# A change to a kernel

A Trainium2 kernel in Tile. Each change is traced through the code before it is run; then its result is given, and at the end why.

## The inputs

From the reference program:

~~~python
D_MODEL = 1024
BATCH = 1
SEQ = 1024
DEPTH = 1
DEC_BATCH = 8
DEC_SEQ = 4
PAST_LEN = 1024
PAGE_SIZE = 128
N_HEADS = 8
HEAD_DIM = 64
ATT_WIDTH = N_HEADS * HEAD_DIM
CONV_WIDTH = 512
CONV_K = 31
FFN_HIDDEN = -(-8 * D_MODEL // (3 * 256)) * 256
Q_BLOCK = 128
FORGET_BIAS = 7.0
EPS = 1e-6
NEG_INF = -1e30
Q_OFF = 0
K_OFF = Q_OFF + ATT_WIDTH
V_OFF = K_OFF + ATT_WIDTH
F_OFF = V_OFF + ATT_WIDTH
GLU_OFF = F_OFF + N_HEADS
GA_OFF = GLU_OFF + 2 * CONV_WIDTH
GB_OFF = GA_OFF + D_MODEL
N_IN = GB_OFF + D_MODEL
kernel_name = 'fox_conformer_gated_hybrid_step'
~~~

The reference program's inputs, by name, type and shape:

~~~text
x_prompt: float32 [1, 1024, 1024]
x_sample: float32 [8, 4, 1024]
c_prompt: float32 [1, 1024]
c_sample: float32 [8, 1024]
cache_k: float32 [1, 80, 128, 8, 64]
cache_v: float32 [1, 80, 128, 8, 64]
cache_logf: float32 [1, 80, 128, 8]
state_conv: float32 [1, 8, 30, 512]
page_table: int32 [8, 8]
rms1_g: float32 [1, 1024]
rms2_g: float32 [1, 1024]
w_ada: float32 [1, 1024, 6144]
b_ada: float32 [1, 6144]
w_in: float32 [1, 1024, 4616]
b_in: float32 [1, 4616]
dw_w: float32 [1, 31, 512]
dw_b: float32 [1, 512]
ln_g: float32 [1, 512]
ln_b: float32 [1, 512]
w_pa: float32 [1, 512, 1024]
w_pb: float32 [1, 512, 1024]
b_pb: float32 [1, 1024]
w_o: float32 [1, 1024, 1024]
w_ffn_in: float32 [1, 1024, 5632]
w_ffn_out: float32 [1, 2816, 1024]
final_g: float32 [1024]
~~~

## The kernel

This version passes the check below.

~~~python
from contextlib import ExitStack
import numpy as np
import concourse.bass as bass
import concourse.tile as tile
from concourse import mybir
from concourse._compat import with_exitstack
F32 = mybir.dt.float32
F32R = mybir.dt.float32r
I32 = mybir.dt.int32
AF = mybir.ActivationFunctionType
OP = mybir.AluOpType
PSUM = bass.MemoryType.PSUM
DRAM = bass.MemoryType.DRAM
P = 128
D = 1024
NP = 1024
DB, DT = 8, 4
NS = DB * DT
T = NP + NS
H, HD = 8, 64
CW, KC = 512, 31
KL = KC - 1
FF = 2816
NPG = 8
NPHYS = 80
KD = D // P
HT = FF // P
EPS = 1e-6
NEG = -1e30
TP = 7
CH = ((0, 384), (384, 384), (768, 288))
ONPOOL = ((1, 3, 5, 7), (1, 3, 5, 7), (1, 4, 6))
ENDS = ((656, 400), (0, 400), (400, 256))
UW = KL + NP + DB * (KL + DT)
V_RMS1, V_RMS2, V_FIN, V_BPB = 0, 8, 16, 24
V_DWB, V_LNG, V_LNB = 32, 36, 40
V_BQ, V_BK, V_BA, V_BB, V_BGA, V_BGB = 44, 48, 52, 56, 60, 68
V_ADA, V_DW = 76, 124
V_N = V_DW + 4 * KC
C_ID, C_ONE, C_MASK, C_SEL, C_BT, C_BSEL, C_TJ, C_HM, C_NM, C_BM, C_TR = (
    0, 128, 256, 384, 640, 672, 928, 932, 940, 944, 960)
C_N = 964
def _consts():
    c = np.zeros((P, C_N), np.float32)
    c[:, C_ID:C_ID + P] = np.eye(P)
    c[:, C_ONE:C_ONE + P] = 1.0
    i = np.arange(P)
    c[:, C_MASK:C_MASK + P] = np.where(i[None, :] > i[:, None], -NEG, 0.0)
    hp, bb, h2, t = i // 32, i // 8 % 4, i // 4 % 2, i % 4
    for g in range(2):
        b, h = 4 * g + bb, 2 * hp + h2
        c[b * 8 + h, C_SEL + g * P + i] = 1.0
        for j in range(4):
            c[b * 4 + j, C_BSEL + g * P + i] = 1.0
        c[i, C_BM + g * 8 + b] = 1.0
    r = np.arange(NS)
    c[:NS, C_BT:C_BT + NS] = (r[:, None] // 4 == r[None, :] // 4) & (r[:, None] <= r[None, :])
    c[r, C_TJ + r % 4] = 1.0
    c[i, C_HM + 2 * hp + h2] = 1.0
    c[:, C_NM:C_NM + 4] = np.where(np.arange(4)[None, :] > t[:, None], NEG, 0.0)
    c[i, C_TR + t] = 1.0
    return c
@with_exitstack
def hybrid_step(ctx, tc, xT, cT, vec, bvf, con, stT, ptab, ptabr, kcT, vc, lfc, w_ada, w_in, w_vfa, w_vfb,
                w_pa, w_pb, w_o, w_fi, w_fo, yT, kT, vO, vsO, lfO, ucp, ucs):
    nc = tc.nc
    pe, act, dve, pool, sp = nc.tensor, nc.scalar, nc.vector, nc.gpsimd, nc.sync
    def mkpool(**kw):
        return tc.alloc_tile_pool(reuse_waits="tile", **kw)
    cst = mkpool(name="cst", bufs=1)
    wp = mkpool(name="wp", bufs=1)
    ap = mkpool(name="ap", bufs=1)
    dram = ctx.enter_context(tc.tile_pool(name="dram", bufs=1, space=DRAM))
    psp = ctx.enter_context(tc.tile_pool(name="psp", bufs=1, space=PSUM))
    mm_tags = ["mm"]
    def ps_mm():
        mm_tags.append(mm_tags.pop(0))
        return psp.tile([P, 512], F32, name="mm", tag=mm_tags[-1], bufs=2)
    def ps_s():
        return psp.tile([P, 512], F32, name="pss", tag="S", bufs=2)
    def ps_tr():
        return psp.tile([P, 512], F32, name="ptr", tag="tr", bufs=2)
    st_tags = ["st"]
    def ps_st():
        st_tags.append(st_tags.pop(0))
        return psp.tile([P, 512], F32, name="pst", tag=st_tags[-1], bufs=1)
    def ps_pv():
        return psp.tile([P, 512], F32, name="ppv", tag="pv", bufs=1)
    def ev(pool_, tag, bufs, shape=(P, 384)):
        return pool_.tile(list(shape), F32, name=tag, tag=tag, bufs=bufs)
    C = cst.tile([P, C_N], F32, name="con")
    V = cst.tile([P, V_N], F32, name="vec")
    cTt = cst.tile([P, KD, 32], F32, name="cT")
    mod = cst.tile([P, 48, 9], F32, name="mod")
    gP = cst.tile([P, 2, KD], F32, name="gP")
    gS = cst.tile([P, 2, KD, DB], F32, name="gS")
    ident = C[:, C_ID:C_ID + P]
    ones = C[:, C_ONE:C_ONE + P]
    sm = mkpool(name="sm", bufs=1)
    x0 = mkpool(name="x0", bufs=1)
    xt = []
    sp.dma_start(cTt, cT.rearrange("p (k r) -> p k r", k=KD))
    in_order = tc.keep_in_program_order
    def load_x(c):
        o, n = CH[c]
        t = x0.tile([P, KD, n], F32, name=f"x{c}")
        in_order(sp.dma_start(t, xT[:, KD * o:KD * (o + n)].rearrange("p (k n) -> p k n", k=KD)))
        xt.append(t)
    act.activation(cTt, cTt, AF.Silu)
    wap = mkpool(name="wap", bufs=1, side="right")
    def ada(i, pl, tag, bufs, psum):
        ps = psum()
        for k in range(KD):
            w = pl.tile([P, KD, P], F32, name="wa", tag=tag, bufs=bufs).rearrange("p a b -> p (a b)")
            d = sp.dma_start(w, w_ada[k * P:(k + 1) * P, i * 1024:(i + 1) * 1024])
            if i < 2:
                in_order(d)
            for g in range(4):
                pe.matmul(ps[32 * g:32 * g + 32, :256], cTt[:, k, :], w[:, g * 256:(g + 1) * 256],
                          start=(k == 0), stop=(k == KD - 1))
        s = ev(wp, "gev", 4)
        act.copy(s[:, :256], ps[:, :256])
        pt = psum()
        for q in range(2):
            pe.transpose(pt[:, q * P:(q + 1) * P], s[:, q * P:(q + 1) * P], ident)
        src = pt[:, :256].rearrange("p (q g r) -> p g q r", q=2, g=4)[:, :, :, 0:9]
        b = V[:, V_ADA + i * 8:V_ADA + i * 8 + 8].rearrange("p (g q) -> p g q", g=4)
        dve.tensor_tensor(mod[:, i * 8:(i + 1) * 8, :].rearrange("p (g q) r -> p g q r", g=4),
                          src, b.unsqueeze(3).broadcast_to([P, 4, 2, 9]), OP.add)
    def gains(i, vcol, sc):
        g = V[:, vcol:vcol + KD]
        dve.scalar_tensor_tensor(gP[:, i, :], mod[:, sc:sc + KD, 0], 1.0, g, op0=OP.add, op1=OP.mult)
        dve.scalar_tensor_tensor(gS[:, i, :, :], mod[:, sc:sc + KD, 1:9], 1.0,
                                 g.unsqueeze(2).broadcast_to([P, KD, DB]), op0=OP.add, op1=OP.mult)
    def rstd(s, n, denom):
        nb = -(-n // P)
        nf = n // P
        v = sm.tile([P, 4], F32, name="rv", tag="rv", bufs=2)
        if n % P:
            pool.memset(v, 1.0)
        ps = ps_st()
        for b in range(nb):
            m = min(P, n - b * P)
            pe.matmul(ps[:m, b:b + 1], s[:, b * P:b * P + m], ones[:, 0:1], start=True, stop=True)
        dve.tensor_scalar(v[:, :nf], ps[:, :nf], 1.0 / denom, EPS, OP.mult, OP.add)
        if n % P:
            dve.tensor_scalar(v[:n % P, nf:nb], ps[:n % P, nf:nb], 1.0 / denom, EPS, OP.mult, OP.add)
        v = v[:, :nb]
        y = sm.tile([P, 4], F32, name="ry", tag="ry", bufs=2)[:, :nb]
        t = sm.tile([P, 4], F32, name="rt", tag="rt", bufs=2)[:, :nb]
        dve.tensor_scalar(t.bitcast(I32), v.bitcast(I32), 1, None, OP.logical_shift_right)
        dve.tensor_scalar(y.bitcast(I32), t.bitcast(I32), -1.0, float(0x5F3759DF), OP.mult, OP.add)
        for _ in range(3):
            dve.tensor_tensor(t, y, y, OP.mult)
            dve.scalar_tensor_tensor(t, t, -0.5, v, op0=OP.mult, op1=OP.mult)
            dve.scalar_tensor_tensor(y, t, 1.5, y, op0=OP.add, op1=OP.mult)
        dg = sm.tile([P, 400], F32, name="dg", tag="dg", bufs=1)
        pr = ps_st()
        for b in range(nb):
            m = min(P, n - b * P)
            dve.tensor_scalar(dg[:m, b * P:b * P + m], ident[:m, :m], y[:m, b:b + 1], None, OP.mult)
            pe.matmul(pr[:, b * P:b * P + m], ones[:m, :], dg[:m, b * P:b * P + m], start=True, stop=True)
        return pr
    def sumsq(tiles, n, eng=dve):
        s = sm.tile([P, 400], F32, name="ssum", tag="ssum", bufs=2)
        for i, t in enumerate(tiles):
            if i == 0:
                act.activation(s[:, :n], t, AF.Square)
            else:
                q = ev(sm, "sq", 2, (P, 400))
                act.activation(q[:, :n], t, AF.Square)
                eng.tensor_tensor(s[:, :n], s[:, :n], q[:, :n], OP.add)
        return s
    A = {}
    def act_tiles(c):
        n = CH[c][1]
        return (ap.tile([P, KD, n], F32R, name=f"ah{c}", tag=f"ah{c}", bufs=1),
                ap.tile([P, KD, n], F32R, name=f"al{c}", tag=f"al{c}", bufs=1))
    def modulate(c, x, pr, i, sh, pl, eng):
        o, n = CH[c]
        npr = min(n, NP - o)
        ah, al = A[c] = act_tiles(c)
        for k in range(KD):
            t = ev(pl, "mt", 3)
            dve.scalar_tensor_tensor(t[:, :npr], x[:, k, :npr], gP[:, i, k:k + 1], pr[:, :npr],
                                     op0=OP.mult, op1=OP.mult)
            m = mod[:, sh + k, 0:1]
            if k % 2 and eng is not dve:
                eng.tensor_scalar(t[:, :npr], t[:, :npr], m, None, OP.add)
                act.copy(ah[:, k, :npr], t[:, :npr])
                eng.tensor_tensor(al[:, k, :npr], t[:, :npr], ah[:, k, :npr].bitcast(F32), OP.subtract)
            else:
                act.activation(ah[:, k, :npr], t[:, :npr], AF.Identity, bias=m)
                dve.scalar_tensor_tensor(al[:, k, :npr], t[:, :npr], m, ah[:, k, :npr].bitcast(F32),
                                         op0=OP.add, op1=OP.subtract)
        if n > npr:
            t = ev(pl, "ms", 1, (P, KD, DB, DT))
            tf = t.rearrange("p k b t -> p k (b t)")
            dve.tensor_tensor(t, x[:, :, npr:n].rearrange("p k (b t) -> p k b t", t=DT),
                              gS[:, i, :, :].unsqueeze(3).broadcast_to([P, KD, DB, DT]), OP.mult)
            dve.tensor_tensor(tf, tf, pr[:, npr:n].unsqueeze(1).broadcast_to([P, KD, NS]), OP.mult)
            dve.tensor_tensor(t, t, mod[:, sh:sh + KD, 1:9].unsqueeze(3).broadcast_to([P, KD, DB, DT]),
                              OP.add)
            act.copy(ah[:, :, npr:n], tf)
            dve.tensor_tensor(al[:, :, npr:n], tf, ah[:, :, npr:n].bitcast(F32), OP.subtract)
    def normalise(c):
        n = CH[c][1]
        x = xt[c]
        pr = rstd(sumsq([x[:, k, :] for k in range(KD)], n), n, D)
        for k in range(KD):
            dve.tensor_tensor(x[:, k, :], x[:, k, :], pr[:, :n], OP.mult)
    def scale_normal(c):
        x = xt[c]
        for k in range(KD):
            dve.tensor_scalar(x[:, k, :], x[:, k, :], gP[:, 0, k:k + 1], None, OP.mult)
    def shift_normal(c):
        x = xt[c]
        ah, al = A[c] = act_tiles(c)
        for k in range(KD):
            sh = mod[:, k, 0:1]
            act.activation(ah[:, k, :], x[:, k, :], AF.Identity, bias=sh)
            dve.scalar_tensor_tensor(al[:, k, :], x[:, k, :], sh, ah[:, k, :].bitcast(F32),
                                     op0=OP.add, op1=OP.subtract)
    def split_w(src, nk, eng=dve, pl=wp, tags=("wh", "wl"), bufs=2, q=sp, pinned=False):
        raw = wp.tile([P, KD, P], F32, name="wr", tag="wr", bufs=3)
        wh = pl.tile([P, KD, P], F32R, name="wh", tag=tags[0], bufs=bufs)
        wl = pl.tile([P, KD, P], F32R, name="wl", tag=tags[1], bufs=bufs)
        d = q.dma_start(raw[:, :nk, :], src.rearrange("p (k n) -> p k n", n=P))
        if pinned:
            in_order(d)
        act.copy(wh[:, :nk, :], raw[:, :nk, :])
        eng.tensor_tensor(wl[:, :nk, :], raw[:, :nk, :], wh[:, :nk, :].bitcast(F32), OP.subtract)
        return wh, wl
    def split_ahead(*args, **kw):
        with tc.high_priority():
            return split_w(*args, **kw)
    def mm3(ps, w, k, nk, xh, xl, n):
        wh, wl = w
        pe.matmul(ps[:, :n], wh[:, k, :], xh, start=(k == 0), stop=False)
        pe.matmul(ps[:, :n], wh[:, k, :], xl, start=False, stop=False)
        pe.matmul(ps[:, :n], wl[:, k, :], xh, start=False, stop=(k == nk - 1))
    def gemm(ps, w, xs, nk, n):
        for k in range(nk):
            mm3(ps, w, k, nk, *xs(k), n)
    def gemm_a(w, c, ps=None):
        ps = ps_mm() if ps is None else ps
        ah, al = A[c]
        gemm(ps, w, lambda k: (ah[:, k, :], al[:, k, :]), KD, CH[c][1])
        return ps
    def w_in_tile(i, eng=dve, q=sp):
        return split_ahead(w_in[i], KD, eng, q=q)
    w0p = mkpool(name="w0p", bufs=1)
    load_x(0)
    in_order(sp.dma_start(C[:, :C_MASK], con[:, :C_MASK]))
    in_order(sp.dma_start(V, vec))
    normalise(0)
    ada(1, wap, "wa", 6, ps_tr)
    gains(0, V_RMS1, 8)
    scale_normal(0)
    first = []
    def first_w(i, eng, *where):
        first.append(split_w(w_in[(0, 4, 1, 5)[i]], KD, eng, *where, pinned=True))
    first_w(0, dve, w0p, ("wh0", "wl0"))
    ada(0, wap, "wa", 6, ps_tr)
    first_w(1, dve, w0p, ("wh0", "wl0"))
    wap.release()
    shift_normal(0)
    load_x(1)
    first_w(2, pool)
    first_w(3, pool)
    load_x(2)
    sp.dma_start(C[:, C_MASK:], con[:, C_MASK:])
    for c in (1, 2):
        n = CH[c][1]
        x = xt[c]
        pr = rstd(sumsq([x[:, k, :] for k in range(KD)], n, (dve, pool)[c - 1]), n, D)
        modulate(c, x, pr, 0, 0, w0p, pool)
    qp = None
    qkD = [[[dram.tile([P, NP], F32, name=f"qkD{p}{w}{r}") for r in range(2)] for w in range(2)] for p in range(4)]
    def qk_out(p, what, c, ps):
        o, n = CH[c]
        npr = min(n, NP - o)
        t = ev(wp, "gev", 4)
        hi = qp.tile([P, 384], F32R, name="qkh", tag="qkh", bufs=3)
        lo = qp.tile([P, 384], F32R, name="qkl", tag="qkl", bufs=3)
        if what == 0:
            act.activation(t[:, :n], ps[:, :n], AF.Identity, bias=bq8[:, p:p + 1], scale=HD ** -0.5)
        else:
            act.activation(t[:, :n], ps[:, :n], AF.Identity, bias=V[:, V_BK + p:V_BK + p + 1])
            act.dma_start(kT[p, :, o:o + n], t[:, :n])
        if what == 0:
            act.activation(hi[:, :npr], t[:, :npr], AF.Copy, scale=-1.0)
            dve.scalar_tensor_tensor(lo[:, :npr], t[:, :npr], -1.0, hi[:, :npr].bitcast(F32),
                                     op0=OP.mult, op1=OP.subtract)
        else:
            act.copy(hi[:, :npr], t[:, :npr])
            dve.tensor_tensor(lo[:, :npr], t[:, :npr], hi[:, :npr].bitcast(F32), OP.subtract)
        act.dma_start(qkD[p][what][0][:, o:o + npr], hi[:, :npr].bitcast(F32))
        act.dma_start(qkD[p][what][1][:, o:o + npr], lo[:, :npr].bitcast(F32))
        if c == 2:
            pool.tensor_copy((qs, ks)[what][:, p, :], t[:, n - NS:n])
    qs = cst.tile([P, 4, NS], F32, name="qs")
    ks = cst.tile([P, 4, NS], F32, name="ks")
    bq8 = cst.tile([P, 4], F32, name="bq8")
    dve.tensor_scalar(bq8, V[:, V_BQ:V_BQ + 4], HD ** -0.5, None, OP.mult)
    qp = mkpool(name="qp", bufs=1)
    for c in range(3):
        for i, w in enumerate(first):
            qk_out(i // 2, i % 2, c, gemm_a(w, c))
    qp.release()
    w0p.release()
    x0.release()
    rrp = mkpool(name="rrp", bufs=1, side="right")
    lfp = mkpool(name="lfp", bufs=1, side="right")
    tabr = lfp.tile([DB * NPG, 1], I32, name="tabr")
    sp.dma_start(tabr, ptabr)
    L = lfp.tile([64, NPG, P], F32, name="L")
    Lg = lfp.tile([64, H * P], F32, name="Lg")
    pool.indirect_dma_start(out=Lg, out_offset=None, in_=lfc,
                            in_offset=bass.IndirectOffsetOnAxis(ap=tabr[:, :1], axis=0))
    lfD = dram.tile([DB, NPG, H, P], F32, name="lfD")
    act.dma_start(lfD.rearrange("b j h s -> (b j) (h s)"), Lg)
    for b in range(DB):
        act.dma_start(L[b * H:(b + 1) * H, :, :], lfD[b].rearrange("j h s -> h j s"))
    RR = rrp.tile([64, NP + 1], F32, name="RR")
    pool.memset(RR[:, 0:1], 0.0)
    Lf = L.rearrange("p j s -> p (j s)")
    dve.tensor_tensor_scan(RR[:, 1:], Lf, Lf, 0.0, OP.add, OP.bypass)
    lfp.release()
    big = mkpool(name="big", bufs=1, side="right")
    ap2 = mkpool(name="ap2", bufs=1)
    Vs = ap2.tile([NS, CW], F32, name="Vs")
    lgf = ap2.tile([P, 9, H], F32, name="lgf")
    fz = ap2.tile([P, 9, H], F32, name="fz")
    Cq = ap2.tile([P, 8, H], F32, name="Cq")
    acD = [dram.tile([P, T], F32, name=f"acD{ct}") for ct in range(4)]
    cvD = [dram.tile([P, T], F32, name=f"cvD{ct}") for ct in range(4)]
    oD = [dram.tile([P, T], F32, name=f"oD{p}") for p in range(4)]
    vD = [dram.tile([P, 8, 2, P], F32, name=f"vD{p}") for p in range(4)]
    qp = mkpool(name="qp2", bufs=1)
    for p in range(2, 4):
        for what in range(2):
            w = w_in_tile(4 * what + p)
            for c in range(3):
                qk_out(p, what, c, gemm_a(w, c))
    qp.release()
    gD = {}
    def gate_steps(i, *wq):
        which, j = divmod(i, KD)
        w = w_in_tile(16 + i, *wq)
        for c in range(3):
            n = CH[c][1]
            ps = ps_mm()
            ah, al = A[c]
            for k in range(KD):
                mm3(ps, w, k, KD, ah[:, k, :], al[:, k, :], n)
                if k < KD - 1:
                    yield
            t = ev(wp, "gev", 4)
            vcol = (V_BGA, V_BGB)[which] + j
            act.activation(t[:, :n], ps[:, :n], AF.Identity, bias=V[:, vcol:vcol + 1])
            gD[which, j, c] = dram.tile([P, n], F32, name=f"gD{which}_{j}_{c}")
            act.dma_start(gD[which, j, c], t[:, :n])
            yield
    def gate(i, *wq):
        for _ in gate_steps(i, *wq):
            pass
    def glu(ct):
        u = cvp.tile([P, UW], F32, name="u", tag="u", bufs=2)
        us = u[:, KL + NP:].rearrange("p (b i) -> p b i", b=DB)
        pool.memset(u[:, 0:KL], 0.0)
        sp.dma_start(us[:, :, 0:KL], stT[ct].rearrange("p (b i) -> p b i", b=DB))
        wb = w_in_tile(12 + ct, pool, pool)
        sg = []
        for c in range(3):
            n = CH[c][1]
            ps = gemm_a(wb, c)
            t = ev(cvp, "sg", 4)
            act.activation(t[:, :n], ps[:, :n], AF.Sigmoid, bias=V[:, V_BB + ct:V_BB + ct + 1])
            sg.append(t)
        wa = w_in_tile(8 + ct, pool, pool)
        for c in range(3):
            o, n = CH[c]
            npr = min(n, NP - o)
            ps = gemm_a(wa, c)
            ba = V[:, V_BA + ct:V_BA + ct + 1]
            dve.scalar_tensor_tensor(u[:, KL + o:KL + o + npr], ps[:, :npr], ba, sg[c][:, :npr],
                                     op0=OP.add, op1=OP.mult)
            if n > npr:
                dve.scalar_tensor_tensor(us[:, :, KL:], ps[:, npr:n].rearrange("p (b t) -> p b t", t=DT), ba,
                                         sg[c][:, npr:n].rearrange("p (b t) -> p b t", t=DT),
                                         op0=OP.add, op1=OP.mult)
        act.dma_start(ucp[ct], u[:, NP:NP + KL])
        act.dma_start(ucs[ct].rearrange("p (b i) -> p b i", b=DB), us[:, :, DT:])
        with tc.high_priority(offset=-3000):
            a = cvp.tile([P, T], F32, name="acc", tag="acc", bufs=2)
            b = V[:, V_DWB + ct:V_DWB + ct + 1]
            wv = V[:, V_DW + ct * KC:V_DW + (ct + 1) * KC]
            dve.tensor_scalar(a[:, :NP], u[:, 0:NP], wv[:, 0:1], b, OP.mult, OP.add)
            a2 = cvp.tile([P, NP], F32, name="acc2", tag="acc2", bufs=1)
            for o in (0, 512):
                for j in range(KC - TP, KC):
                    t = a2[:, o:o + 512]
                    if j > KC - TP:
                        t = cvp.tile([P, 512], F32, name="tap", tag="tap", bufs=2)
                    act.activation(t, u[:, j + o:j + o + 512], AF.Copy, scale=wv[:, j:j + 1])
                    if j > KC - TP:
                        pool.tensor_tensor(a2[:, o:o + 512], a2[:, o:o + 512], t, OP.add)
            for j in range(1, KC - TP):
                dve.scalar_tensor_tensor(a[:, :NP], u[:, j:j + NP], wv[:, j:j + 1], a[:, :NP],
                                         op0=OP.mult, op1=OP.add)
            dve.tensor_tensor(a[:, :NP], a[:, :NP], a2, OP.add)
            pr = cvp.tile([P, DB, KC], F32, name="cpr", tag="cpr", bufs=2)
            as_ = a[:, NP:].rearrange("p (b t) -> p b t", t=DT)
            for t in range(DT):
                pool.tensor_tensor(pr, us[:, :, t:t + KC], wv.unsqueeze(1).broadcast_to([P, DB, KC]), OP.mult)
                dve.tensor_reduce(as_[:, :, t], pr, mybir.AxisListType.X, OP.add)
            dve.tensor_scalar(a[:, NP:], a[:, NP:], b, None, OP.add)
        act.dma_start(acD[ct], a)
    vfb = big.tile([P, 520], F32, name="vfb", tag="mrow", bufs=1)
    sp.dma_start(vfb, bvf.broadcast_to([P, 520]))
    pool.memset(fz, 0.0)
    for half, (src, w0, nw) in enumerate(((w_vfa, 0, 256), (w_vfb, 256, 264))):
        raw = big.tile([P, KD, nw], F32, name="vr", tag="big", bufs=4)
        sp.dma_start(raw, src.rearrange("p (k n) -> p k n", k=KD))
        wh = big.tile([P, KD, nw], F32R, name="vh", tag="big", bufs=4)
        wl = big.tile([P, KD, nw], F32R, name="vl", tag="big", bufs=4)
        with tc.high_priority():
            act.copy(wh, raw)
            dve.tensor_tensor(wl, raw, wh.bitcast(F32), OP.subtract)
        for i in range(9):
            c, b = i // 3, i % 3
            m = P if i < 8 else NS
            ah, al = A[c]
            ps = ps_mm()
            for k in range(KD):
                th, tl = ah[:, k, b * P:b * P + m], al[:, k, b * P:b * P + m]
                pe.matmul(ps[:m, :nw], th, wh[:, k, :], start=(k == 0), stop=False)
                pe.matmul(ps[:m, :nw], th, wl[:, k, :], start=False, stop=False)
                pe.matmul(ps[:m, :nw], tl, wh[:, k, :], start=False, stop=(k == KD - 1))
            dst = ev(wp, "gev", 4)[:, :256] if i < 8 else Vs[:, w0:w0 + 256]
            dve.tensor_tensor(dst, ps[:m, :256], vfb[:m, w0:w0 + 256], OP.add)
            if i < 8:
                act.dma_start(vO[:, i * CW + w0:i * CW + w0 + 256], dst)
                vs_ = dst.rearrange("p (a h d) -> p a h d", a=2, h=2)
                vh = big.tile([P, 2, 2, P], F32R, name="vhl", tag="vhl", bufs=2)
                act.copy(vh[:, :, :, 0:HD], vs_)
                dve.tensor_tensor(vh[:, :, :, HD:P], vs_, vh[:, :, :, 0:HD].bitcast(F32), OP.subtract)
                for p in range(2):
                    act.dma_start(vD[2 * half + p][:, i, :, :], vh[:, p, :, :].bitcast(F32))
            if half:
                dve.tensor_tensor(fz[:m, i, :], ps[:m, 256:264], vfb[:m, 512:520], OP.add)
    act.dma_start(vsO, Vs)
    fl = fz.rearrange("p i h -> p (i h)")
    lo = lgf.rearrange("p i h -> p (i h)")
    e = sm.tile([P, 72], F32, name="lge")
    d = sm.tile([P, 72], F32, name="lgd")
    s2 = sm.tile([P, 72], F32, name="lgs")
    dve.scalar_tensor_tensor(e, fl, -1.0, fl, op0=OP.mult, op1=OP.min)
    act.activation(e, e, AF.Exp)
    dve.tensor_scalar(d, e, 2.0, None, OP.add)
    dve.reciprocal(d, d)
    dve.tensor_tensor(e, e, d, OP.mult)
    dve.tensor_tensor(s2, e, e, OP.mult)
    dve.tensor_scalar(d, s2, 1.0 / 17, None, OP.mult)
    for i in range(7, 0, -1):
        dve.scalar_tensor_tensor(d, d, 1.0 / (2 * i + 1), s2, op0=OP.add, op1=OP.mult)
    dve.scalar_tensor_tensor(d, d, 1.0, e, op0=OP.add, op1=OP.mult)
    dve.tensor_scalar(lo, fl, 0.0, None, OP.min)
    dve.scalar_tensor_tensor(lo, d, -2.0, lo, op0=OP.mult, op1=OP.add)
    act.dma_start(lfO, lo)
    big.release()
    cvp = mkpool(name="cvp", bufs=1)
    glu(0)
    dcp = mkpool(name="dcp", bufs=1, side="right")
    tab = dcp.tile([1, DB * NPG], I32, name="tab")
    sp.dma_start(tab, ptab)
    rows = dcp.tile([P, NP], F32, name="rows", tag="L", bufs=1)
    for q in range(2):
        pt = ps_tr()
        for i in range(4):
            pe.transpose(pt[:H, i * P:(i + 1) * P], lgf[:, 4 * q + i, :], ident)
        act.copy(rows[:H, q * 512:(q + 1) * 512], pt[:H, :])
    crow = dcp.tile([P, NP + DT], F32, name="crow", tag="dt", bufs=1)[:, :NP]
    dve.tensor_tensor_scan(crow[:H, :], rows[:H, :], rows[:H, :], 0.0, OP.add, OP.bypass)
    cD = dram.tile([H, NP], F32, name="cD")
    act.dma_start(cD, crow[:H, :])
    pt = ps_tr()
    for i in range(8):
        pe.transpose(pt[:, i * H:(i + 1) * H], crow[:H, i * P:(i + 1) * P], ident[:H, :H])
    dve.tensor_copy(Cq, pt[:, :8 * H].rearrange("p (i h) -> p i h", h=H))
    def load_page(eng, dst, src, b, j):
        i = b * NPG + NPG - 1 - j
        ins = nc.cur_bb.bb.instructions
        n0 = len(ins)
        r = eng.value_load(tab[0:1, i:i + 1], min_val=0, max_val=NPHYS - 1)
        eng.dma_start(dst, src[bass.ds(r, 1), :, :].rearrange("o p n -> (o p) n"))
        for x in nc.cur_bb.bb.instructions[n0:]:
            tc.stamp_issue_order_token(x, f"pages{eng is pool}")
    def load_k(b, half):
        t = dcp.tile([P, 4, 4, P], F32, name="kt", tag="kv", bufs=4)
        for j in range(4):
            load_page(sp, t[:, j, :, :].rearrange("p a s -> p (a s)"), kcT, b, 4 * half + j)
        return t
    def load_v(g, j):
        t = dcp.tile([P, 4, CW], F32, name="vt", tag="kv", bufs=4)
        for bb in range(4):
            load_page(sp, t[:, bb, :], vc, 4 * g + bb, j)
        return t
    Q4 = dcp.tile([P, 2, 4, 4, 32], F32, name="Q4")
    pool.memset(Q4, 0.0)
    for bb in range(4):
        for h2 in range(2):
            sl = slice(64 * h2, 64 * h2 + 64)
            o = bb * 8 + h2 * 4
            pool.tensor_copy(Q4[sl, :, :, bb, o:o + 4].rearrange("p g a t -> p a g t"),
                             qs[sl, :, :].rearrange("p a (g b t) -> p a g b t", g=2, t=DT)[:, :, :, bb, :])
    pc = ps_pv()
    pe.matmul(pc[:NS, :H], C[:NS, C_BT:C_BT + NS], lgf[:NS, 8, :], start=True, stop=True)
    cn = dcp.tile([NS, H], F32, name="cn")
    dve.tensor_copy(cn, pc[:NS, :H])
    cx = dcp.tile([NS, DT, H], F32, name="cx")
    dve.tensor_tensor(cx, cn.unsqueeze(1).broadcast_to([NS, DT, H]),
                      C[:NS, C_TJ:C_TJ + 4].unsqueeze(2).broadcast_to([NS, DT, H]), OP.mult)
    def decode_group(g):
        pc = ps_pv()
        pe.matmul(pc[:, :DT * H], C[:NS, C_BSEL + g * P:C_BSEL + (g + 1) * P], cx.rearrange("p t h -> p (t h)"),
                  start=True, stop=True)
        w4 = dcp.tile([P, DT, H], F32, name="w4", tag="w4", bufs=1)
        dve.tensor_tensor(w4, pc[:, :DT * H].rearrange("p (t h) -> p t h", h=H),
                          C[:, C_HM:C_HM + H].unsqueeze(1).broadcast_to([P, DT, H]), OP.mult)
        cn4 = dcp.tile([P, DT], F32, name="cn4", tag="cn4", bufs=1)
        dve.tensor_reduce(cn4, w4, mybir.AxisListType.X, OP.add)
        ct = dcp.tile([P, 2 * DT], F32, name="ct", tag="ct", bufs=1)
        dve.tensor_tensor(ct[:, :DT], cn4, C[:, C_TR:C_TR + 4], OP.mult)
        cr = sm.tile([P, 4], F32, name="cr", tag="st", bufs=6)
        dve.tensor_reduce(cr[:, 0:1], ct[:, :DT], mybir.AxisListType.X, OP.add)
        dve.tensor_tensor(ct[:, DT:], C[:, C_NM:C_NM + 4], cn4, OP.subtract)
        sel = C[:64, C_SEL + g * P:C_SEL + (g + 1) * P]
        pss = [ps_s(), ps_s()]
        psn = ps_pv()
        for half in range(2):
            pe.matmul(pss[half], sel, RR[:, half * 512:half * 512 + 512], start=True, stop=False,
                      skip_group_check=True)
        for bb in range(4):
            b = 4 * g + bb
            for half in range(2):
                kt = load_k(b, half)
                for hp in range(4):
                    pe.matmul(pss[half][32 * hp:32 * hp + 32, :], Q4[:, g, hp, bb, :],
                              kt[:, :, hp, :], start=False, stop=(bb == 3),
                              skip_group_check=True)
            for hp in range(4):
                pe.matmul(psn[32 * hp:32 * hp + 32, 0:DT], Q4[:, g, hp, bb, :], ks[:, hp, b * DT:(b + 1) * DT],
                          start=(bb == 0), stop=(bb == 3))
        t = dcp.tile([P, NP + DT], F32, name="dt", tag="dt", bufs=1)
        for half in range(2):
            dve.tensor_scalar(t[:, half * 512:half * 512 + 512], pss[half], cr[:, 0:1], None, OP.add)
        dve.scalar_tensor_tensor(t[:, NP:], psn[:, 0:DT], cr[:, 0:1], ct[:, DT:], op0=OP.add, op1=OP.add)
        dve.tensor_reduce(cr[:, 1:2], t, mybir.AxisListType.X, OP.max)
        dve.tensor_scalar(cr[:, 1:2], cr[:, 1:2], -1.0, None, OP.mult)
        act.activation(t, t, AF.Exp, bias=cr[:, 1:2], accum_out=cr[:, 2:3])
        dve.reciprocal(cr[:, 3:4], cr[:, 2:3])
        dve.tensor_scalar(t, t, cr[:, 3:4], None, OP.mult)
        def by_seq(x):
            return x.rearrange("p (b a r) -> p a b r", a=4, b=4)
        pT = dcp.tile([P, NPG, P], F32, name="pT", tag="L", bufs=1)
        for half in range(2):
            pt = ps_tr()
            for j in range(4):
                pe.transpose(pt[:, j * P:(j + 1) * P], t[:, (4 * half + j) * P:(4 * half + j + 1) * P], ident)
            for j in range(4):
                (act.copy, dve.tensor_copy)[j % 2](by_seq(pT[:, 4 * half + j, :]),
                                                   pt[:, j * P:(j + 1) * P].rearrange("p (a b r) -> p a b r", a=4, b=4))
        pn = dcp.tile([P, DB, DT], F32, name="pn", tag="pn", bufs=1)
        dve.tensor_tensor(pn, t[:, NP:].unsqueeze(1).broadcast_to([P, DB, DT]),
                          C[:, C_BM + g * 8:C_BM + g * 8 + 8].unsqueeze(2).broadcast_to([P, DB, DT]), OP.mult)
        ptn = ps_tr()
        pe.transpose(ptn[:NS, :P], pn.rearrange("p b t -> p (b t)"), ident)
        pTn = dcp.tile([NS, P], F32, name="pTn", tag="pTn", bufs=1)
        act.copy(by_seq(pTn), ptn[:NS, :P].rearrange("p (a b r) -> p a b r", a=4, b=4))
        po = ps_pv()
        for j in range(-1, NPG):
            v = load_v(g, j) if j >= 0 else None
            for bb in range(4):
                cols = slice(32 * bb, 32 * bb + 32)
                pe.matmul(po[cols, :], pT[:, j, cols] if v else pTn[:, cols], v[:, bb, :] if v else Vs,
                          start=(j < 0), stop=(j == NPG - 1))
        od = dcp.tile([P, CW], F32, name="od", tag="dt", bufs=1)
        act.copy(od, po)
        pt = ps_tr()
        for hp in range(4):
            pe.transpose(pt[:, hp * P:(hp + 1) * P], od[:, hp * P:(hp + 1) * P], ident)
        os_ = dcp.tile([P, 4, 4, DT], F32, name="os", tag="os", bufs=1)
        for hp in range(4):
            blk = pt[:, hp * P:(hp + 1) * P].rearrange("p (b h t) -> p b h t", b=4, h=H)
            for h2 in range(2):
                sl = slice(64 * h2, 64 * h2 + 64)
                dve.tensor_copy(os_[sl, hp, :, :], blk[sl, :, 2 * hp + h2, :])
            act.dma_start(oD[hp][:, NP + g * 16:NP + g * 16 + 16], os_[:, hp, :, :].rearrange("p b t -> p (b t)"))
    for g in range(2):
        decode_group(g)
    glu(1)
    gate(15, pool, pool)
    glu(2)
    gate(14, pool, pool)
    gate(13, pool, pool)
    glu(3)
    for i in (12, 11, 10):
        gate(i, pool, pool)
    cvp.release()
    dcp.release()
    rrp.release()
    def conv_ln(c):
        o, n = CH[c]
        xc = []
        for ct in range(4):
            t = ev(atp, "xc", 4)[:, :n]
            sp.dma_start(t, acD[ct][:, o:o + n])
            xc.append(t)
        s = sm.tile([P, 400], F32, name="lnsum", tag="ssum", bufs=2)
        pool.tensor_tensor(s[:, :n], xc[0], xc[1], OP.add)
        for ct in (2, 3):
            pool.tensor_tensor(s[:, :n], s[:, :n], xc[ct], OP.add)
        dve.tensor_scalar(s[:, :n], s[:, :n], 1.0 / CW, None, OP.mult)
        pm = ps_st()
        pe.matmul(pm[:, :n], ones, s[:, :n], start=True, stop=True)
        for ct in range(4):
            dve.tensor_tensor(xc[ct], xc[ct], pm[:, :n], OP.subtract)
        pr = rstd(sumsq(xc, n, pool), n, CW)
        for ct in range(4):
            g = V[:, V_LNG + ct:V_LNG + ct + 1]
            b = V[:, V_LNB + ct:V_LNB + ct + 1]
            dve.scalar_tensor_tensor(xc[ct], xc[ct], g, pr[:, :n], op0=OP.mult, op1=OP.mult)
            t = ev(sm, "sq", 2, (P, 400))
            act.activation(t[:, :n], xc[ct], AF.Sigmoid, bias=b)
            dve.scalar_tensor_tensor(xc[ct], xc[ct], b, t[:, :n], op0=OP.add, op1=OP.mult)
            act.dma_start(cvD[ct][:, o:o + n], xc[ct])
    identr = ap2.tile([P, P], F32R, name="identr")
    maskr = ap2.tile([P, P], F32R, name="maskr")
    act.copy(identr, ident)
    act.copy(maskr, C[:, C_MASK:C_MASK + P])
    atp = mkpool(name="atp", bufs=1)
    atl = mkpool(name="atl", bufs=1, side="right")
    def ptile(c2):
        if c2 > 1:
            return atp.tile([P, NP], F32, name="px", tag="px", bufs=4)
        return atp.tile([P, 512], F32, name="py", tag="py", bufs=4)
    def softmax_rows(h, i, t, ck, q, k, kl):
        sl = slice(64 * (h % 2), 64 * (h % 2) + 64)
        n = P * (i + 1)
        m = sm.tile([P, 4], F32, name="mx", tag="mx", bufs=6)
        prev = 3e38
        qb = slice(i * P, (i + 1) * P)
        for nm, s0 in enumerate(range(0, n, 512)):
            w = min(512, n - s0)
            ps = ps_s()
            pe.matmul(ps[:, :w], q[:, qb], k[:, s0:s0 + w], start=True, stop=False)
            if s0 + w == n:
                pe.matmul(ps[:, w - P:w], identr, maskr, start=False, stop=False)
            pe.matmul(ps[:, :w], q[sl, qb], kl[sl, s0:s0 + w], start=False, stop=True)
            dve.tensor_tensor_reduce(out=t[:, s0:s0 + w], in0=ps[:, :w], in1=ck[:, s0:s0 + w], scale=1.0, scalar=prev,
                                     op0=OP.add, op1=OP.min, accum_out=m[:, nm:nm + 1])
            prev = m[:, nm:nm + 1]
        cq = Cq[:, i, h:h + 1]
        st = sm.tile([P, 4], F32, name="st", tag="st", bufs=6)
        dve.scalar_tensor_tensor(st[:, 1:2], prev, cq, cq, op0=OP.subtract, op1=OP.add)
        act.activation(t[:, :n], t[:, :n], AF.Exp, bias=st[:, 1:2], scale=-1.0, accum_out=st[:, 2:3])
        dve.reciprocal(st[:, 3:4], st[:, 2:3])
        if h % 2 and i % 2:
            act.activation(t[:, :n], t[:, :n], AF.Copy, scale=st[:, 3:4])
        else:
            dve.tensor_scalar(t[:, :n], t[:, :n], st[:, 3:4], None, OP.mult)
        return t
    heads = {}
    def load_head(h):
        p, h2 = divmod(h, 2)
        qd, kd = qkD[p]
        sl = slice(64 * h2, 64 * h2 + 64)
        def head_tile(name, dt=F32R):
            return atl.tile([P, NP], dt, name=name, tag=f"{name}{h2}", bufs=1)
        q, k, kl = head_tile("q2"), head_tile("k2"), head_tile("kl")
        ck, vh = head_tile("ck", F32), head_tile("vh").rearrange("p (b n) -> p b n", n=P)
        for r in range(2):
            sp.dma_start(q[64 * r:64 * r + 64, :].bitcast(F32), qd[r ^ h2][sl, :])
            sp.dma_start(k[64 * r:64 * r + 64, :].bitcast(F32), kd[0][sl, :])
        sp.dma_start(kl[sl, :].bitcast(F32), kd[1][sl, :])
        sp.dma_start(ck, cD[h:h + 1, :].broadcast_to([P, NP]))
        sp.dma_start(vh.bitcast(F32), vD[p][:, :, h2, :])
        heads[h] = (q, k, kl, ck, vh)
    def scores(h, c2):
        q, k, kl, ck, _ = heads[h]
        return [softmax_rows(h, 2 * c2 + i, ptile(c2), ck, q, k, kl) for i in range(2)]
    def weighted(h, c2, pr):
        p, h2 = divmod(h, 2)
        vh = heads[h][4]
        po = ps_pv()
        def turn(kb2):
            pt = ps_tr()
            th = atp.tile([P, 512], F32R, name="pth", tag="pth", bufs=3)
            tl = atp.tile([P, 512], F32R, name="ptl", tag="ptl", bufs=3)
            slots = [(0, 0, 0), (0, 1, P)] + ([(1, 1, 2 * P)] if kb2 == c2 else [(1, 0, 2 * P), (1, 1, 3 * P)])
            for kb, i, off in slots:
                kk = (2 * kb2 + kb) * P
                pe.transpose(pt[:, off:off + P], pr[i][:, kk:kk + P], ident)
            w = P * len(slots)
            act.copy(th[:, :w], pt[:, :w])
            dve.tensor_tensor(tl[:, :w], pt[:, :w], th[:, :w].bitcast(F32), OP.subtract)
            return th, tl
        def times_v(kb2, th, tl):
            last = kb2 == c2
            for kb in range(2):
                lhs = vh[:, 2 * kb2 + kb, :]
                cols = slice(P, 256) if last and kb else slice(0, 256)
                src = slice(256, 256 + (cols.stop - cols.start)) if kb else slice(0, 256)
                pe.matmul(po[:, cols], lhs, th[:, src], start=(kb2 == 0 and kb == 0), stop=False)
                pe.matmul(po[:, cols], lhs, tl[:, src], start=False, stop=(last and kb == 1))
        held = []
        for kb2 in range(c2 + 1):
            held.append((kb2, *turn(kb2)))
            if len(held) > 1:
                times_v(*held.pop(0))
        times_v(*held[0])
        half = ev(atp, "half", 1, (64, 256))
        ot = ev(atp, "ot", 2, (64, 256))
        act.copy(half, po[64:128, :256])
        dve.tensor_tensor(ot, po[0:64, :256], half, OP.add)
        act.dma_start(oD[p][64 * h2:64 * h2 + 64, c2 * 256:(c2 + 1) * 256], ot)
    units = [(h, c2) for h in range(H) for c2 in (3, 1, 2, 0)]
    ready = []
    load_head(0)
    load_head(1)
    for n, u in enumerate(units):
        ready.append((*u, scores(*u)))
        if n in (0, 8, 16):
            conv_ln(n // 8)
        if len(ready) > 2:
            weighted(*ready.pop(0))
        if n % 4 == 1 and 4 < n < 28:
            load_head(n // 4 + 1)
    for x in ready:
        weighted(*x)
    for i in range(9, -1, -1):
        gate(i, pool, sp)
        if 4 <= i < 8:
            ada(9 - i, wp, "wr", 3, ps_mm)
    gains(1, V_RMS2, 32)
    atl.release()
    atp.release()
    ap2.release()
    mm_tags += ["S", "tr"]
    st_tags.append("pv")
    lt = mkpool(name="lt", bufs=1)
    X = lt.tile([P, KD, T], F32, name="X")
    ykp = mkpool(name="ykp", bufs=1)
    def split_act(src):
        r = []
        for k in range(4):
            raw = ykp.tile([P, T], F32, name="yr", tag="yr", bufs=2)
            sp.dma_start(raw, src[k])
            hi = ykp.tile([P, T], F32R, name="yh", tag="yh", bufs=5)
            lo = ykp.tile([P, T], F32R, name="yl", tag="yl", bufs=5)
            act.copy(hi, raw)
            dve.tensor_tensor(lo, raw, hi.bitcast(F32), OP.subtract)
            r.append((hi, lo))
        return r
    def branch(which, src, w_p, out):
        xs = split_act(src)
        for j in range(KD):
            w = split_ahead(w_p[j], 4, pool)
            for c in range(3):
                o, n = CH[c]
                zg = ev(wp, "gev", 4)
                sp.dma_start(zg[:, :n], gD[which, j, c])
                act.activation(zg[:, :n], zg[:, :n], AF.Sigmoid)
                ps = ps_mm()
                gemm(ps, w, lambda k: (xs[k][0][:, o:o + n], xs[k][1][:, o:o + n]), 4, n)
                out(j, c, ps, zg)
    def out_b(j, c, ps, zg):
        o, n = CH[c]
        dve.scalar_tensor_tensor(X[:, j, o:o + n], ps[:, :n], V[:, V_BPB + j:V_BPB + j + 1], zg[:, :n],
                                 op0=OP.add, op1=OP.mult)
    def out_a(j, c, ps, zg):
        o, n = CH[c]
        if j == 0:
            A[c] = act_tiles(c)
        ah, al = A[c]
        dve.tensor_tensor(zg[:, :n], ps[:, :n], zg[:, :n], OP.mult)
        dve.tensor_tensor(zg[:, :n], zg[:, :n], X[:, j, o:o + n], OP.add)
        act.copy(ah[:, j, :], zg[:, :n])
        dve.tensor_tensor(al[:, j, :], zg[:, :n], ah[:, j, :].bitcast(F32), OP.subtract)
    branch(1, cvD, w_pb, out_b)
    branch(0, oD, w_pa, out_a)
    ykp.release()
    lt2 = mkpool(name="lt2", bufs=1)
    def residual(dst, ps, j, o, n, md, src):
        npr = min(n, NP - o)
        dve.scalar_tensor_tensor(dst[:, :npr], ps[:, :npr], mod[:, md + j, 0:1], src[:, :npr],
                                 op0=OP.mult, op1=OP.add)
        if n > npr:
            t = sm.tile([P, NS], F32, name="rs", tag="rs", bufs=2)
            dve.tensor_tensor(t.rearrange("p (b t) -> p b t", t=DT),
                              ps[:, npr:n].rearrange("p (b t) -> p b t", t=DT),
                              mod[:, md + j, 1:9].unsqueeze(2).broadcast_to([P, DB, DT]), OP.mult)
            dve.tensor_tensor(dst[:, npr:n], src[:, npr:n], t, OP.add)
    def sq_add(s, j, x, n, eng=dve):
        if j == 0:
            act.activation(s[:, :n], x, AF.Square)
        else:
            q = ev(sm, "sq", 2, (P, 400))
            act.activation(q[:, :n], x, AF.Square)
            eng.tensor_tensor(s[:, :n], s[:, :n], q[:, :n], OP.add)
    for c in range(3):
        o, n = CH[c]
        s = sm.tile([P, 400], F32, name="s1", tag="ssum", bufs=2)
        for j in range(KD):
            w = split_ahead(w_o[j], KD, dve, lt2, ("wh3", "wl3"), 3)
            xr = ev(lt2, "xr", 3)
            sp.dma_start(xr[:, :n], xT[:, KD * o + j * n:KD * o + (j + 1) * n])
            ps = gemm_a(w, c)
            residual(X[:, j, o:o + n], ps, j, o, n, 16, xr)
            sq_add(s, j, X[:, j, o:o + n], n)
        pr = rstd(s, n, D)
        modulate(c, X[:, :, o:o + n], pr, 1, 24, lt2, dve)
    lt2.release()
    fp = mkpool(name="fp", bufs=1)
    groups, g0 = [], 0
    for n in (4, 4, 4, 4, 3, 3):
        groups.append((g0, n))
        g0 += n
    ff = []
    def hidden(t, order):
        fh = fp.tile([P, T], F32R, name="fh", tag="fh", bufs=6)
        fl = fp.tile([P, T], F32R, name="fl", tag="fl", bufs=6)
        ff.append((fh, fl))
        w = [split_ahead(w_fi[r * HT + t], KD) for r in range(2)]
        sg = {}
        for r, c in order:
            o, n = CH[c]
            ps = gemm_a(w[r], c)
            if r == 0:
                sg[c] = ev(wp, "gev", 4)
                act.activation(sg[c][:, :n], ps[:, :n], AF.Silu)
            else:
                q = sg[c]
                dve.tensor_tensor(q[:, :n], ps[:, :n], q[:, :n], OP.mult)
                act.copy(fh[:, o:o + n], q[:, :n])
                dve.tensor_tensor(fl[:, o:o + n], q[:, :n], fh[:, o:o + n].bitcast(F32), OP.subtract)
    def ffn_out(j, w, o, n):
        ps = ps_mm()
        gemm(ps, w, lambda k: (ff[k][0][:, o:o + n], ff[k][1][:, o:o + n]), len(ff), n)
        residual(X[:, j, o:o + n], ps, j, o, n, 40, X[:, j, o:o + n])
    for g0, ng in groups[:-1]:
        ff.clear()
        for t in range(g0, g0 + ng):
            hidden(t, [(r, c) for r in range(2) for c in range(3)] if t else
                   [(0, 0), (0, 1), (1, 0), (1, 1), (0, 2), (1, 2)])
        for j in range(KD):
            w = split_ahead(w_fo[j][:, g0 * P:(g0 + ng) * P], ng)
            for o, n in CH:
                ffn_out(j, w, o, n)
    g0, ng = groups[-1]
    ff.clear()
    for t in range(g0, g0 + ng):
        hidden(t, [(r, c) for r in range(2) for c in range(3)])
    woh = ap.tile([P, KD, ng, P], F32R, name="woh", tag="ah0", bufs=1)
    wol = ap.tile([P, KD, ng, P], F32R, name="wol", tag="al0", bufs=1)
    for j in range(KD):
        raw = wp.tile([P, KD, P], F32, name="wr", tag="wr", bufs=3)
        sp.dma_start(raw[:, :ng, :], w_fo[j][:, g0 * P:(g0 + ng) * P].rearrange("p (k n) -> p k n", n=P))
        act.copy(woh[:, j, :, :], raw[:, :ng, :])
        dve.tensor_tensor(wol[:, j, :, :], raw[:, :ng, :], woh[:, j, :, :].bitcast(F32), OP.subtract)
    for e, (o, n) in enumerate(ENDS):
        s = sm.tile([P, 400], F32, name="s2", tag="ssum", bufs=2)
        for j in range(KD):
            ffn_out(j, (woh[:, j, :, :], wol[:, j, :, :]), o, n)
            xj = X[:, j, o:o + n]
            sq_add(s, j, xj, n, dve if e == 2 else pool)
            act.activation(xj, xj, AF.Copy, scale=V[:, V_FIN + j:V_FIN + j + 1])
        with tc.high_priority():
            pr = rstd(s, n, D)
        prs = ap.tile([P, KD * CH[1 + e // 2][1]], F32, name="prs", tag=("ah1", "al1", "ah2")[e], bufs=1)
        act.copy(prs[:, :n], pr[:, :n])
        yc = yT[:, KD * o:KD * (o + n)].rearrange("p (k n) -> p k n", k=KD)
        for half in range(2):
            for j in range(4 * half, 4 * half + 4):
                xj = X[:, j, o:o + n]
                if j in ONPOOL[e]:
                    pool.tensor_tensor(xj, xj, prs[:, :n], OP.mult)
                else:
                    dve.tensor_tensor(xj, xj, pr[:, :n], OP.mult)
            ks_ = slice(4 * half, 4 * half + 4)
            sp.dma_start(yc[:, ks_, :], X[:, ks_, o:o + n])
    fp.release()
    lt.release()
    sm.release()
    ap.release()
    wp.release()
    cst.release()
def _tiles(w, cols=P):
    k, n = w.shape
    return np.ascontiguousarray(w.reshape(k // P, P, n // cols, cols).transpose(2, 1, 0, 3)).reshape(
        n // cols, P, -1)
def _cols(v):
    return v.reshape(-1, P).T
def _layout(i):
    x = np.concatenate([i["x_prompt"].reshape(NP, D), i["x_sample"].reshape(NS, D)])
    xk = x.T.reshape(KD, P, T)
    xT = np.concatenate([xk[:, :, o:o + n].transpose(1, 0, 2).reshape(P, -1) for o, n in CH], 1)
    c = np.concatenate([i["c_prompt"], i["c_sample"], np.zeros((23, D), np.float32)])
    w_in, b_in = i["w_in"][0], i["b_in"][0]
    vec = np.concatenate(
        [_cols(v) for v in (i["rms1_g"][0], i["rms2_g"][0], i["final_g"], i["b_pb"][0], i["dw_b"][0], i["ln_g"][0],
                            i["ln_b"][0], b_in[:1024], b_in[1544:], i["b_ada"][0])] +
        [i["dw_w"][0].T.reshape(4, P, KC).transpose(1, 0, 2).reshape(P, -1)], 1)
    kc = i["cache_k"][0].reshape(NPHYS, P, 4, P)[:, ::-1]
    return dict(
        xT=xT, cT=c.T.reshape(KD, P, 32).transpose(1, 0, 2).reshape(P, -1), vec=vec,
        bvf=b_in[None, 1024:1544], con=_consts(),
        stT=i["state_conv"][0].transpose(2, 0, 1).reshape(4, P, DB * KL),
        ptab=i["page_table"].reshape(1, -1), ptabr=i["page_table"][:, ::-1].reshape(-1, 1),
        kcT=kc.transpose(0, 3, 2, 1).reshape(NPHYS, P, CW),
        vc=i["cache_v"][0].reshape(NPHYS, P, CW)[:, ::-1],
        lfc=i["cache_logf"][0][:, ::-1].transpose(0, 2, 1).reshape(NPHYS, H * P),
        w_ada=i["w_ada"][0],
        w_in=_tiles(np.concatenate([w_in[:, :1024], w_in[:, 1544:]], 1)),
        w_vfa=_tiles(w_in[:, 1024:1280], 256)[0], w_vfb=_tiles(w_in[:, 1280:1544], 264)[0],
        w_pa=_tiles(i["w_pa"][0]), w_pb=_tiles(i["w_pb"][0]), w_o=_tiles(i["w_o"][0]),
        w_fi=_tiles(i["w_ffn_in"][0]), w_fo=_tiles(i["w_ffn_out"][0]))
_OUTS = dict(yT=(P, KD * T), kT=(4, P, T), vO=(P, 8 * CW), vsO=(NS, CW), lfO=(P, 9 * H),
             ucp=(4, P, KL), ucs=(4, P, DB * KL))
def _unlayout(r):
    y = np.empty((D, T), np.float32)
    for o, n in ENDS:
        y[:, o:o + n] = r["yT"][:, KD * o:KD * (o + n)].reshape(P, KD, n).transpose(1, 0, 2).reshape(D, n)
    y = y.T
    k = r["kT"].reshape(CW, T).T
    v = r["vO"].reshape(P, 8, CW).transpose(1, 0, 2)
    lf = r["lfO"].reshape(P, 9, H).transpose(1, 0, 2)
    cp = r["ucp"].reshape(CW, KL).T
    cs = r["ucs"].reshape(CW, DB, KL).transpose(1, 2, 0)
    outs = (y[:NP].reshape(1, NP, D), y[NP:].reshape(DB, DT, D),
            k[:NP].reshape(1, 1, 8, P, H, HD), v.reshape(1, 1, 8, P, H, HD), lf[:8].reshape(1, 1, 8, P, H),
            cp.reshape(1, 1, KL, CW), k[NP:].reshape(1, DB, DT, H, HD), r["vsO"].reshape(1, DB, DT, H, HD),
            lf[8, :NS].reshape(1, DB, DT, H), cs.reshape(1, DB, KL, CW))
    return tuple(np.ascontiguousarray(o) for o in outs)
def kernel(**inputs):
    import concourse.bacc as bacc
    from concourse.bass_utils import run_bass_kernel_spmd
    arrays = {k: np.ascontiguousarray(v) for k, v in _layout({k: np.asarray(v) for k, v in inputs.items()}).items()}
    nc = bacc.Bacc("TRN2", target_bir_lowering=False, num_devices=1)
    aps = {n: nc.dram_tensor(n, a.shape, mybir.dt.from_np(a.dtype), kind="ExternalInput").ap()
           for n, a in arrays.items()}
    for n, shape in _OUTS.items():
        aps[n] = nc.dram_tensor(n, shape, F32, kind="ExternalOutput").ap()
    with tile.TileContext(nc, schedule_with_timeline_sim=True) as tc:
        hybrid_step(tc, **aps)
    r = run_bass_kernel_spmd(nc, [arrays], core_ids=[0])
    return _unlayout(r.results[0])
~~~

## The check

Each version is built for the chip and then run in the instruction-level simulator with its race detector on. The run must end, and the outputs must be finite and agree with the reference within bounds. A version can fail by a data race, a semaphore race, a deadlock, NaN or inf, wrong values, a read of memory that it has not written, or a refusal by the build. The simulator fills memory that was never written with NaN and refuses most reads of bytes that still belong to an earlier tile. Tile gives a tile its slot at its first write; tiles of one tag take their slots in the order in which the code first writes them, while other ready work may be reordered; a deadlock over slots is found when the kernel is built.

## Change 1, to the kernel above

~~~diff
--- before.py
+++ after.py
@@ -221,10 +221,11 @@
             act.activation(ah[:, k, :], x[:, k, :], AF.Identity, bias=sh)
             dve.scalar_tensor_tensor(al[:, k, :], x[:, k, :], sh, ah[:, k, :].bitcast(F32),
                                      op0=OP.add, op1=OP.subtract)
+    fp = None
     def split_w(src, nk, eng=dve, pl=wp, tags=("wh", "wl"), bufs=2, q=sp, pinned=False):
         raw = wp.tile([P, KD, P], F32, name="wr", tag="wr", bufs=3)
-        wh = pl.tile([P, KD, P], F32R, name="wh", tag=tags[0], bufs=bufs)
-        wl = pl.tile([P, KD, P], F32R, name="wl", tag=tags[1], bufs=bufs)
+        wh, wl = [pl.tile([P, T if pl is fp else KD * P], F32R, name=nm, tag=tg, bufs=bufs)[:, :KD * P].rearrange(
+            "p (k n) -> p k n", n=P) for nm, tg in zip(("wh", "wl"), tags)]
         d = q.dma_start(raw[:, :nk, :], src.rearrange("p (k n) -> p k n", n=P))
         if pinned:
             in_order(d)
@@ -740,10 +741,10 @@
             load_head(n // 4 + 1)
     for x in ready:
         weighted(*x)
-    for i in range(9, -1, -1):
+    for i in (9, 8, 6, 5, 4, 3, 2, 1, 0):
         gate(i, pool, sp)
-        if 4 <= i < 8:
-            ada(9 - i, wp, "wr", 3, ps_mm)
+        if 3 <= i < 7:
+            ada(8 - i, wp, "wr", 3, ps_mm)
     gains(1, V_RMS2, 32)
     atl.release()
     atp.release()
@@ -786,10 +787,11 @@
             A[c] = act_tiles(c)
         ah, al = A[c]
         dve.tensor_tensor(zg[:, :n], ps[:, :n], zg[:, :n], OP.mult)
-        dve.tensor_tensor(zg[:, :n], zg[:, :n], X[:, j, o:o + n], OP.add)
+        (pool if j < KD - 1 else dve).tensor_tensor(zg[:, :n], zg[:, :n], X[:, j, o:o + n], OP.add)
         act.copy(ah[:, j, :], zg[:, :n])
         dve.tensor_tensor(al[:, j, :], zg[:, :n], ah[:, j, :].bitcast(F32), OP.subtract)
     branch(1, cvD, w_pb, out_b)
+    gate(7, pool, sp)
     branch(0, oD, w_pa, out_a)
     ykp.release()
     lt2 = mkpool(name="lt2", bufs=1)
@@ -829,13 +831,13 @@
         groups.append((g0, n))
         g0 += n
     ff = []
-    def hidden(t, order):
+    def hidden(t, w=None):
         fh = fp.tile([P, T], F32R, name="fh", tag="fh", bufs=6)
         fl = fp.tile([P, T], F32R, name="fl", tag="fl", bufs=6)
         ff.append((fh, fl))
-        w = [split_ahead(w_fi[r * HT + t], KD) for r in range(2)]
+        w = w or [split_ahead(w_fi[r * HT + t], KD) for r in range(2)]
         sg = {}
-        for r, c in order:
+        def part(r, c):
             o, n = CH[c]
             ps = gemm_a(w[r], c)
             if r == 0:
@@ -846,15 +848,31 @@
                 dve.tensor_tensor(q[:, :n], ps[:, :n], q[:, :n], OP.mult)
                 act.copy(fh[:, o:o + n], q[:, :n])
                 dve.tensor_tensor(fl[:, o:o + n], q[:, :n], fh[:, o:o + n].bitcast(F32), OP.subtract)
+        return part
+    def hidden_all(t):
+        part = hidden(t)
+        for r in range(2):
+            for c in range(3):
+                part(r, c)
+    def hidden_first():
+        w = [[split_ahead(w_fi[r * HT], KD, pool) for r in range(2)]]
+        w.append([split_ahead(w_fi[r * HT + 1], KD, pool, fp, ("fh", "fl"), 6) for r in range(2)])
+        parts = [hidden(t, w[t]) for t in range(2)]
+        for cs in ((0, 1), (2,)):
+            for part in parts:
+                for r in range(2):
+                    for c in cs:
+                        part(r, c)
     def ffn_out(j, w, o, n):
         ps = ps_mm()
         gemm(ps, w, lambda k: (ff[k][0][:, o:o + n], ff[k][1][:, o:o + n]), len(ff), n)
         residual(X[:, j, o:o + n], ps, j, o, n, 40, X[:, j, o:o + n])
     for g0, ng in groups[:-1]:
         ff.clear()
-        for t in range(g0, g0 + ng):
-            hidden(t, [(r, c) for r in range(2) for c in range(3)] if t else
-                   [(0, 0), (0, 1), (1, 0), (1, 1), (0, 2), (1, 2)])
+        if g0 == 0:
+            hidden_first()
+        for t in range(g0 or 2, g0 + ng):
+            hidden_all(t)
         for j in range(KD):
             w = split_ahead(w_fo[j][:, g0 * P:(g0 + ng) * P], ng)
             for o, n in CH:
@@ -862,7 +880,7 @@
     g0, ng = groups[-1]
     ff.clear()
     for t in range(g0, g0 + ng):
-        hidden(t, [(r, c) for r in range(2) for c in range(3)])
+        hidden_all(t)
     woh = ap.tile([P, KD, ng, P], F32R, name="woh", tag="ah0", bufs=1)
     wol = ap.tile([P, KD, ng, P], F32R, name="wol", tag="al0", bufs=1)
     for j in range(KD):
~~~

### Trace

1. Hunks in diff order.
- `split_w`: `fp = None` is added. `wh`/`wl` become 2-D tiles of `KD * P` columns, or `T` columns if `pl is fp`, viewed as `p k n`. Tags are wh/wl, wh0/wl0, wh3/wl3, and now fh/fl.
- Gate loop: index 7 leaves it. `ada(8 - i, ...)` runs under `3 <= i < 7`. Tags wh/wl, wr, gev, PSUM mm; buffers `mod` and `gD`.
- `out_a`: the X addition goes to pool for j < 7.
- `gate(7, pool, sp)` now sits between the two branches.
- `hidden` takes an optional `w` and returns `part`; `hidden_all` and `hidden_first` are new. Tags fh/fl (6 each), wh/wl (2), wr (3), gev (4), PSUM mm/S/tr.
- Group loops: `hidden_first()` runs when `g0 == 0`, followed by `range(g0 or 2, g0 + ng)`. The last group uses `hidden_all`.

2. Is `fp` bound when `split_w` runs early? `fp = None` precedes every call, and `fp = mkpool(name="fp", bufs=1)` rebinds the same function-level variable, which the closure sees. Early calls pass wp, w0p or lt2, so `pl is fp` is false and the width is 8*128 = 1024. With fp the width is T = 1056, cut by `[:, :KD * P]` to 1024. The rearrange gives [128, 8, 128], the shape that `wh[:, :nk, :]` and `wh[:, k, :]` expect. `zip(("wh", "wl"), tags)` unpacks into two APs. The bitcast is taken on a view of equal element size, contiguous along the last dim. It closes there.

3. Bytes: a wh slot was 8*128*4 = 4096 B per partition and still is. An fp weight has 1056*4 = 4224 B, the size of `fh = fp.tile([P, T], F32R, ...)`, with the same dtype. No tag grows.

4. Does the renumbered loop still produce every `mod` block? Trips: i = 9 and 8, gates only; i = 6 gives ada(2); i = 5 ada(3); i = 4 ada(4); i = 3 ada(5); i = 2, 1, 0 gates only. Previously i = 7, 6, 5, 4 gave 2, 3, 4, 5. `gains(1, V_RMS2, 32)` reads block 4, written in the i = 4 trip. Residual columns 16 and 40 are blocks 2 and 5, and shift 24 is block 3. All are written before their first reader.

5. Does `gD[0, 7, c]` exist when it is read? `gate(7)` gives `divmod(7, 8)` = (0, 7) and makes the three DRAM tiles. Their only reader is `branch(0, oD, w_pa, out_a)` at j = 7, called afterwards. Branch 1 reads only `gD[1, j, c]`, from gates 8 to 15. Gates 10 to 15 ran beside glu, and 9 and 8 lead the loop. The write by `act.dma_start(gD[which, j, c], ...)` and the read by `sp.dma_start(zg...)` go through one tracked DRAM tile, so a completion wait lies between them.

6. Does gate(7) read the right activations? It takes `ah, al = A[c]`. `A[c] = act_tiles(c)` in `out_a` runs at j = 0 of branch 0, after gate(7) is traced; `out_b` never touches A. So gate(7) uses the first modulation. The new tiles share tags ah{c}/al{c} with bufs=1, and their first write waits for release of the old ones, which now includes gate(7)'s matmuls. Those matmuls need only w_in, PSUM and gev, nothing from branch 0, so no cycle forms.

7. Slots around gate(7): `wh` takes w_pb[6], w_pb[7], w_in[23], w_pa[0] in that order. Each is freed by matmuls that need earlier tiles only. `split_ahead` may raise w_pa loads, but first writes within a tag keep code order. In gev, gate(7)'s three `t` tiles come after branch 1's zg and before branch 0's, and each leaves after its store. The late read of `gD[0, 7, c]` follows 21 other zg tiles, so its slot does not block gate(7). PSUM: `mm_tags += ["S", "tr"]` has already run, so gate(7) simply takes three tiles in rotation.

8. Is the pool addition legal? `zg` is an SBUF gev tile: the PSUM read stays in the preceding `dve.tensor_tensor(zg[:, :n], ps[:, :n], zg[:, :n], OP.mult)`. X is SBUF, fully written by branch 1. The Trainium skill's GPSIMD page bars only PSUM from that engine, and no operand here is there. The page's warning about the Q7 cores concerns partitions that another core wrote; this operation is elementwise on each core's own partitions, and its producer is VectorE. The Act copy and the DVE subtraction that follow read zg through tracked waits.

9. `hidden_first` by hand. `w[0]`: two pairs in wp wh/wl, filling both slots. `w[1]`: `split_ahead(w_fi[r * HT + 1], KD, pool, fp, ("fh", "fl"), 6)`, whose positions are src, nk, eng, pl, tags, bufs; correct. Rows are 1 and 23, as t = 1 requires. Four raws pass through three wr slots; the fourth waits for the first copy and subtraction, which need only a wh/wl slot.
The fh tag now holds w1a, w1b, then fh0, fh1 (t = 0, 1), fh2, fh3: six in total; fl is the same. t = 2's weights need wp wh, freed by t = 0's last c = 2 matmul, which comes earlier in code.

10. Can group 1 deadlock on fh? Its first two fh tiles need two slots while fh0..fh3 remain held by `ffn_out`. The slots of w1a and w1b become free after t = 1's c = 2 gemms, which come before. Its next two wait for fh0 and fh1, freed when group 0's `ffn_out` ends; that needs w_fo tiles, written in wh earlier than group 1's third hidden tile. This is six slots for four held plus two, so it closes.

11. The high-priority write into fp falls on space that lt2 gave up after `lt2.release()`. The first writes of w1a wait for lt2's last users on the same bytes. Could an Act copy jump ahead of Act work in modulate(2) that it needs? Priority picks among ready work, and the release depends on all accessors, so the copy is not ready before them. The wait then costs time only: t = 0's chain does not need w1a, and modulate(2) needs no fp tile.

12. Parts: each `hidden` call has its own `w`, `sg`, `fh`, `fl`, so `part` binds per t. Order: t = 0 (r0: c0, c1; r1: c0, c1), t = 1 likewise, then c = 2 for t = 0 and t = 1. `sg[c]` is set at r = 0 before r = 1 reads it, with at most two live against gev's four. All three chunks of every fh are written (0..383, 384..767, 768..1055) before `ffn_out` reads them, including ENDS ranges later. `ff` order is t = 0, 1, 2, 3, matching w_fo columns. fh written over a weight slot covers all 1056 columns, and a weight reads only the 1024 it wrote.

13. Range: g0 = 0 gives 2, 3; g0 = 4 gives 4..7; g0 = 16 gives 16..18; the last group has 19..21. All 22 tiles appear once.

14. Weighing: no fault was found. The riskiest new access is the weights living in fh/fl slots, closed by `ff.append` order and six slots against two plus four. Next is gate(7) beside the A replacement, closed by `A[c] = act_tiles(c)` coming later. The version is expected to pass; the residual doubt is a slot cycle from scheduling.

Verdict before the run: it passes the check (chance of passing: 88 in 100).

### Result

The version passed the check.

## Why change 1 passed

A near version read memory that it had not written, or went out of bounds:

~~~text
RuntimeError: Attempt to read data for sbuf tensor mod_72 (id: 9) accessed memory that's uninitialized
~~~

From that version to this one:

~~~diff
--- before.py
+++ after.py
@@ -744,6 +744,6 @@
     for i in (9, 8, 6, 5, 4, 3, 2, 1, 0):
         gate(i, pool, sp)
-        if 4 <= i < 8:
-            ada(9 - i, wp, "wr", 3, ps_mm)
+        if 3 <= i < 7:
+            ada(8 - i, wp, "wr", 3, ps_mm)
     gains(1, V_RMS2, 32)
     atl.release()
~~~

The easiest place to break was the pairing of `ada` calls with gate trips. Taking 7 out of `for i in (9, 8, 6, 5, 4, 3, 2, 1, 0):` removes one trip on which a modulation block was computed. `if 3 <= i < 7:` with `ada(8 - i, ...)` moves the pairing down by one, so i = 6, 5, 4, 3 make blocks 2, 3, 4, 5.

The near version kept `4 <= i < 8` and `9 - i`. There i = 6, 5, 4 made only blocks 3, 4, 5. `mod[:, i * 8:(i + 1) * 8, :]` for block 2, columns 16 to 23, had no writer. `residual(X[:, j, o:o + n], ps, j, o, n, 16, xr)` reads `mod[:, md + j, 0:1]` from column 16. The message names the tensor `mod_72` and uninitialized memory but no column or instruction, so this read is the likely one; the arithmetic leaves no other unwritten block.

The deciding rule, that a read must follow a write of those bytes, comes from the check and the message. Elsewhere `gate(7, pool, sp)` precedes the j = 7 read of `gD` and the new `A[c]`. The fh and fl tags hold two borrowed weights plus four hidden tiles in six slots each.

The trace in hindsight. The forecast was right. Step 4 decided it: it listed the trips, matched blocks 2 to 5 to i = 6 to 3, and named the readers at columns 16, 24, 32 and 40, the first of which is where the near version fails. One clause of step 11 is too strong: `fh0` shares the `fh` tag with w1a and w1b and is first written after them, so the last part of t = 0's chain does wait for w1a. That weight needs only earlier work, so the conclusion of step 11 stands. The recounts hold: 4096 and 4224 bytes, 21 zg tiles before j = 7, two plus four slots, 22 hidden tiles. The pass settles the doubt about a slot cycle in steps 7, 9, 10 and 11 for this build; step 14 ranked that above the `mod` pairing, though the near run shows the pairing to be a live risk. Chip behaviour was not run.

To carry over. When a trip is removed from a loop whose index also drives another call, list the surviving trips and check that every block read later still has a writer.
